# A change to a kernel

A Trainium2 kernel in raw Bass. Each change is traced through the code before it is run; then its result is given, and at the end why.

## The inputs

From the reference program:

~~~python
D_MODEL = 1024
BATCH = 1
SEQ = 1024
DEPTH = 1
DEC_BATCH = 8
DEC_SEQ = 8
PAST_LEN = 1024
PAGE_SIZE = 128
N_HEADS = 8
QK_NOPE = 64
QK_ROPE = 32
V_HEAD = 64
Q_RANK = 384
KV_RANK = 256
MLA_WIDTH = N_HEADS * V_HEAD
QK_SCALE = (QK_NOPE + QK_ROPE) ** -0.5
ROPE_BASE = 10000.0
Q_BLOCK = 128
N_GROUPS = 8
GROUP_DIM = 64
GMLP_WIDTH = N_GROUPS * GROUP_DIM
CHUNK = 128
OFF_KV = Q_RANK
OFF_KR = OFF_KV + KV_RANK
OFF_G = OFF_KR + QK_ROPE
IN_COLS = OFF_G + 2 * GMLP_WIDTH
MIX_WIDTH = MLA_WIDTH + GMLP_WIDTH
D_FF = -(-8 * D_MODEL // (3 * 256)) * 256
EPS = 1e-6
kernel_name = "hymba_mla_gmlp_decoder_step"
_drawn_inputs = setup_inputs
def setup_inputs(seed: int = 0) -> dict:
    key = jax.random.key(seed)
    ks = iter(jax.random.split(key, 32))
    f32 = jnp.float32
    def nrm(shape, scale):
        return jax.random.normal(next(ks), shape, f32) * scale
    def gain(shape):
        return 1.0 + 0.05 * jax.random.normal(next(ks), shape, f32)
    n_pages = PAST_LEN // PAGE_SIZE
    n_used = DEC_BATCH * n_pages
    n_pool = n_used + (n_used + 3) // 4
    page_table = jax.random.permutation(next(ks), n_pool)[:n_used].reshape(DEC_BATCH, n_pages).astype(jnp.int32)
    return {
        "x_prompt": nrm((BATCH, SEQ, D_MODEL), 1.0),
        "x_sample": nrm((DEC_BATCH, DEC_SEQ, D_MODEL), 1.0),
        "cache_ckv": nrm((DEPTH, n_pool, PAGE_SIZE, KV_RANK), 1.0),
        "cache_krope": nrm((DEPTH, n_pool, PAGE_SIZE, QK_ROPE), 1.0),
        "page_table": page_table,
        "norm1_g": gain((DEPTH, D_MODEL)),
        "w_in": nrm((DEPTH, D_MODEL, IN_COLS), D_MODEL ** -0.5),
        "q_norm_g": gain((DEPTH, Q_RANK)),
        "w_q_up": nrm((DEPTH, Q_RANK, N_HEADS * (QK_NOPE + QK_ROPE)), Q_RANK ** -0.5),
        "kv_norm_g": gain((DEPTH, KV_RANK)),
        "w_uk": nrm((DEPTH, KV_RANK, N_HEADS, QK_NOPE), KV_RANK ** -0.5),
        "w_uv": nrm((DEPTH, KV_RANK, N_HEADS, V_HEAD), KV_RANK ** -0.5),
        "v_norm_g": gain((DEPTH, GMLP_WIDTH)),
        "v_norm_b": nrm((DEPTH, GMLP_WIDTH), 0.02),
        "w_spatial": nrm((DEPTH, N_GROUPS, CHUNK, CHUNK), CHUNK ** -0.5),
        "b_spatial": 1.0 + nrm((DEPTH, N_GROUPS, CHUNK), 0.1),
        "out_norm_mla_g": gain((DEPTH, MLA_WIDTH)),
        "out_norm_gmlp_g": gain((DEPTH, GMLP_WIDTH)),
        "w_out": nrm((DEPTH, MIX_WIDTH, D_MODEL), MIX_WIDTH ** -0.5),
        "norm2_g": gain((DEPTH, D_MODEL)),
        "w_gate": nrm((DEPTH, D_MODEL, D_FF), D_MODEL ** -0.5),
        "w_up": nrm((DEPTH, D_MODEL, D_FF), D_MODEL ** -0.5),
        "w_down": nrm((DEPTH, D_FF, D_MODEL), D_FF ** -0.5),
        "final_norm_g": gain((D_MODEL,)),
    }
def setup_inputs(seed=0):
    import zlib
    import numpy as np
    out = dict(_drawn_inputs(seed))
    spreads = {}
    factors = {'v_norm_b': 2.873}
    for name, (base, spread) in spreads.items():
        noise = np.random.default_rng([zlib.crc32(name.encode()), seed]).standard_normal(out[name].shape)
        drawn = base * np.exp(spread * noise) if base else spread * noise
        out[name] = __import__('jax').numpy.asarray(drawn.astype(out[name].dtype))
    for name, factor in factors.items():
        out[name] = (out[name] * factor).astype(out[name].dtype)
    return out
~~~

## The kernel

This version passes the check below. Parts that the changes do not touch are left out, as marked.

~~~python
from contextlib import ExitStack
import concourse.bass as bass
from concourse import mybir
F32 = mybir.dt.float32
F32R = mybir.dt.float32r
I32 = mybir.dt.int32
ALU = mybir.AluOpType
ACT = mybir.ActivationFunctionType
AX = mybir.AxisListType
P = 128
D = 1024
SEQ = 1024
NB, TS = 8, 8
NS = NB * TS
T = SEQ + NS
KD = D // P
H = 8
NOPE, ROPE, VH = 64, 32, 64
QK = NOPE + ROPE
QR, KVR = 384, 256
KQ, KC = QR // P, KVR // P
G, GD = 8, 64
GW = G * GD
KG = GW // P
FF = 2816
NF = FF // P
PAGES, PAGE, POOL = 8, 128, 80
EPS = 1e-6
SCALE = QK ** -0.5
CH = [(0, 384), (384, 384), (768, 320)]
NC = len(CH)
CH1 = [(0, 128), (128, 256), (384, 384), (768, 320)]
J_N1 = 0
J_N2 = J_N1 + len(CH1)
J_N3 = J_N2 + 2 * NC
J_N4 = J_N3 + NC
J_N5 = J_N4 + NC
# ... lines 38 to 45 stand in the diff
N_V, N_SP, N_U, N_IN = 0, 4, 5, 9
N_HEAD = N_IN + KQ + KC + 1
N_OUT = N_HEAD + 2 * PAIRS
N_FF = N_OUT + KD
MIXED = [*range(KG, 2 * KG), *range(KG)]
U_SPLITS, U_LOWS = (3, 4, 5, 6), (4, 5, 6, 7)
SUM_LAG = 3
BODY = 6
# ... lines 54 to 70 left out
def build(nc, d):
    ctx = ExitStack()
    with ctx:
        class Region:
            def __init__(self, start, end=None):
                self.start, self.here, self.end = start, start, end
            def put(self, name, shape, dt=F32):
                n = 4
                for s in shape[1:]:
                    n *= s
                t = nc.alloc_sbuf_tensor_at(name, shape, dt, offset=self.here)
                self.here += (n + 31) // 32 * 32
                assert self.end is None or self.here <= self.end, name
                return t
        small = Region((nc.sbuf_base + 63) // 64 * 64)
        ident = small.put("ident", [P, P])
        ones = small.put("ones", [P, P])
# ... lines 88 to 98 stand in the diff
        bs, bs8 = small.put("bs", [P, G]), small.put("bs8", [NS, G])
        pages = small.put("pages", [1, NB * PAGES], I32)
        mhalf = small.put("mhalf", [P, 1])
        stat6, mv = small.put("stat6", [P, 2, 6]), small.put("mv", [P, 2, 2])
        sums = small.put("sums", [P, 3])
# ... lines 104 to 109 stand in the diff
        W0 = C0 + 4 * T * KD + 1024
        R0 = W0 + 4 * 4096
        assert R0 + 2 * 4096 <= nc.sbuf_usable_end, (R0 + 8192, nc.sbuf_usable_end)
        raw = Region(R0).put("raw", [P, 2, 1024])
        reg = Region(W0, R0)
        wH, wL = [None, None], [None, None]
        for s in range(2):
            wH[s], wL[s] = reg.put(f"w{s}H", [P, 1024], F32R), reg.put(f"w{s}L", [P, 1024], F32R)
        reg = Region(W0, R0)
# ... lines 119 to 122 left out
        reg = Region(A0, B0)
        hH, hL = reg.put("hH", [P, KD, T], F32R), reg.put("hL", [P, KD, T], F32R)
        reg = Region(B0, C0)
# ... lines 126 to 134 left out
        reg = Region(C0, W0)
        uwH, uwL = reg.put("uwH", [P, KD, GW], F32R), reg.put("uwL", [P, KD, GW], F32R)
        reg = Region(B0, C0 - 4 * KG * T)
# ... lines 138 to 141 left out
        PT1 = reg.here
        ckv = reg.put("ckv", [P, KC, T])
        uvH = reg.put("uvH", [P, KC, P], F32R)
        reg = Region(C0, W0)
# ... lines 146 to 149 left out
        reg = Region(A0, B0)
        kH, kL = reg.put("kH", [P, 2, SEQ], F32R), reg.put("kL", [P, 2, SEQ], F32R)
        qH, qL = reg.put("qH", [P, 2, SEQ], F32R), reg.put("qL", [P, 2, SEQ], F32R)
        hvH, hvL = reg.put("hvH", [P, 8, P], F32R), reg.put("hvL", [P, 8, P], F32R)
        prob = reg.put("prob", [P, prob_at(8)])
        KR0 = reg.here
# ... lines 156 to 174 stand in the diff
        sqm = reg.put("sqm", [P, KG, 384])
        ukT = Region(R0).put("ukT", [NOPE, H, KVR])
        reg = Region(A0, B0)
        mH, mL = reg.put("mH", [P, 2 * KG, T], F32R), reg.put("mL", [P, 2 * KG, T], F32R)
        sq2 = Region(B0).put("sq2", [P, 3, T])
        x2 = Region(C0, W0).put("x2", [P, KD, T])
        reg = Region(B0, C0)
        h2H, h2L = reg.put("h2H", [P, KD, T], F32R), reg.put("h2L", [P, KD, T], F32R)
        sq3 = Region(B0).put("sq3", [P, 10, 384])
        reg = Region(A0, B0)
# ... lines 185 to 190 left out
        ps = ctx.enter_context(nc.psum_tensor("ps", [P, 8, 512], F32))
# ... lines 192 to 194 left out
        def sem(name):
            return ctx.enter_context(nc.semaphore(name))
        ld_norm1, ld_const, ld_cs, ld_uk, ld_uv = (
            sem(n) for n in ("ld_norm1", "ld_const", "ld_cs", "ld_uk", "ld_uv"))
        ld_x = [sem(f"ld_x{c}") for c in range(len(CH1))]
        ld_x2 = [sem(f"ld_x2_{j}") for j in range(4)]
        raw_full = [sem(f"raw_full{s}") for s in range(2)]
        cp_full = [sem(f"cp_full{s}") for s in range(CB)]
        out_v, out_ckv, out_kr, out_y = sem("out_v"), sem("out_ckv"), sem("out_kr"), sem("out_y")
        made, made_r, sp_masked, split_seen, split_hi, split_lo = (
            sem(n) for n in ("made", "made_r", "sp_masked", "split_seen", "split_hi", "split_lo"))
        nm_sq, nm_sum, nm_pick, nm_column, nm_mean, nm_pow, nm_diag, nm_spread = (
            sem("nm_" + n) for n in ("sq", "sum", "pick", "column", "mean", "pow", "diag", "spread"))
        n1_x, n1_hi, n1_lo = (sem("n1_" + n) for n in ("x", "hi", "lo"))
        v_ready, v_gelu, v_b1, v_b2, v_ve, v_rv, v_n1, v_n2, v_fin, v_hi, v_lo = (
            sem("v_" + n) for n in ("ready", "gelu", "b1", "b2", "ve", "rv", "n1", "n2", "fin", "hi", "lo"))
        sp_ready, sp_free = sem("sp_ready"), sem("sp_free")
# ... lines 212 to 222 stand in the diff
        t_ready, t_hi, t_free, pv_x, o_free = (sem(n) for n in ("t_ready", "t_hi", "t_free", "pv_x", "o_free"))
        q4_ready, q4_e = sem("q4_ready"), sem("q4_e")
        s4_ready, s4_mk, s4_mx, s4_nm, s4_exp, s4_rc = (
            sem("s4_" + n) for n in ("ready", "mk", "mx", "nm", "exp", "rc"))
        t4_ready, t4_a, t4_b, t4_new, pv4, o4_tok, o4_ready, o4, a4, a4_e = (
            sem(n) for n in ("t4_ready", "t4_a", "t4_b", "t4_new", "pv4", "o4_tok", "o4_ready", "o4", "a4", "a4_e"))
        n3_x = sem("n3_x")
        m_hi, m_lo, w_ready, w_free = sem("m_hi"), sem("m_lo"), sem("w_ready"), sem("w_free")
        n4_sq, n4_added = sem("n4_sq"), sem("n4_added")
        h2_x, h2_hi, h2_lo = sem("h2_x"), sem("h2_hi"), sem("h2_lo")
        gu_ready, f_silu, f_act, f_hi, f_lo, dn_ready, y_free = (
            sem(n) for n in ("gu_ready", "f_silu", "f_act", "f_hi", "f_lo", "dn_ready", "y_free"))
        n5_sq, n5_add, n5_x = sem("n5_sq"), sem("n5_add"), sem("n5_x")
# ... lines 236 to 238 left out
        CONST = 16 * len(const_loads)
# ... lines 240 to 243 left out
        def _(sp_):
            def piece(n, src, width=1024):
                if n >= 2:
                    sp_.wait_ge(split_lo, n - 1)
                sp_.dma_start(raw[:, n % 2, 0:width], src).then_inc(raw_full[n % 2], 16)
# ... lines 249 to 252 left out
            for t, name in ((ident, "ident"), (g1, "g1")):
                sp_.dma_start(t[:, :], d[name]).then_inc(ld_norm1, 16)
# ... lines 255 to 260 left out
            for t, name in const_loads:
                full = tuple(slice(None) for _ in t.shape)
                sp_.dma_start(t[full], d[name]).then_inc(ld_const, 16)
# ... lines 264 to 267 left out
            sp_.wait_ge(v_fin, NT)
            sp_.dma_start(d["v_out"], vs[0:NS, :]).then_inc(out_v, 16)
            sp_.dma_start(cs[:, :], d["cs"]).then_inc(ld_cs, 16)
            for m in range(KQ + KC + 1):
                piece(N_IN + m, d["w_in"][m])
            for p in range(PAIRS):
                piece(N_HEAD + 2 * p, d["w_qk"][p])
                piece(N_HEAD + 2 * p + 1, d["w_uv"][p], KC * P)
                if p == 0:
                    sp_.wait_ge(n2_x, KQ * NC + KC * NC)
# ... lines 278 to 318 stand in the diff
                    j = m - 2
                    sp_.dma_start(x2[:, 2 * j:2 * j + 2, :], d["x"][:, 2 * j:2 * j + 2, :]).then_inc(ld_x2[j], 16)
                piece(N_OUT + m, d["w_out"][m])
            with sp_.Fori(0, NF // 2) as i:
                for j in range(BODY):
                    n = N_FF + j
                    sp_.wait_ge(split_lo, BODY * i + (n - 1))
                    src = d["w_ff"][bass.ds(BODY * i + j, 1), :, :].rearrange("a p n -> (a p) n")
                    sp_.dma_start(raw[:, n % 2, :], src).then_inc(raw_full[n % 2], 16)
            for c, (c0, n) in enumerate(CH):
                for k in (0, KD // 2):
                    half = slice(k, k + KD // 2)
                    sp_.wait_ge(n5_x, KD * c + k + KD // 2)
                    sp_.dma_start(d["y"][:, half, c0:c0 + n], x2[:, half, c0:c0 + n]).then_inc(out_y, 16)
            sp_.wait_ge(out_v, 16)
            sp_.wait_ge(out_ckv, 16)
            sp_.wait_ge(out_kr, 16)
            sp_.wait_ge(out_y, 2 * 16 * NC)
        @block.gpsimd
        def _(pool):
            def split(n, hi, lo, width=1024, turns=0, i=0):
                r = raw[:, n % 2, 0:width]
                pool.wait_ge(raw_full[n % 2], 16 * (n // 2 + 1) + 8 * turns * i)
                if turns:
                    pool.sem_inc(split_seen, 1)
                pool.tensor_scalar(hi, r, 1.0, 0.0, ALU.mult, ALU.add).then_inc(split_hi, 1)
                if lo is not None:
                    pool.wait_ge(split_hi, n + 1 + turns * i)
                    pool.tensor_tensor(lo, r, hi, ALU.subtract).then_inc(split_lo, 1)
            def power(j):
                pool.wait_ge(nm_mean, j + 1)
                pool.tensor_tensor(rt[:, j % 4, :], ms[:, j % 4, :], mhalf[:, :].broadcast_to((P, 3)),
                                   ALU.pow).then_inc(nm_pow, 1)
# ... lines 352 to 415 left out
            def head_pieces(p):
                if p < 2:
                    pool.wait_ge(z_ready, NC * (KQ + KC + 1 if p else KQ + KC))
                else:
                    pool.wait_ge(gen_ready, GEN * (p - 1))
# ... lines 421 to 424 left out
                split(N_HEAD + 2 * p + 1, uvH[:, :, :].rearrange(flat), uvL[:, :, :].rearrange(flat), KC * P)
            def query_lo(p):
                for hh in range(2):
                    for c, (c0, n) in enumerate(CH):
# ... lines 429 to 436 stand in the diff
                    n = P * (qt + 1)
                    row = prob[:, prob_at(qt):prob_at(qt) + n]
                    pool.wait_ge(s_rc, r + 1)
                    pool.tensor_tensor(row, row, rsm[:, r % 4:r % 4 + 1].broadcast_to((P, n)),
                                       ALU.mult).then_inc(s_pn, 1)
# ... lines 442 to 448 stand in the diff
            head_pieces(1)
            normalise(0)
            for u in range(UNITS):
                p = u // 4
                if u % 4 == 3 and u < UNITS - 1:
                    query_lo(p + 1)
                if u < UNITS - 1:
# ... lines 456 to 467 stand in the diff
                if m >= 3:
                    add_squares(m - 2)
            add_squares(KD - 2)
            def ff_pieces(first, i, after_h2):
# ... lines 472 to 515 left out
        def _(pe):
            def mm3(out, wh, wl, xh, xl, start, stop):
                nc.tensor.matmul(out, wh, xh, start=start, stop=False)
                nc.tensor.matmul(out, wh, xl, start=False, stop=False)
                return nc.tensor.matmul(out, wl, xh, start=False, stop=stop)
# ... lines 521 to 539 left out
            for t in range(NT):
# ... lines 541 to 548 left out
                cols = slice(P * t, P * t + m)
# ... lines 550 to 562 left out
            def spatial():
                pe.wait_ge(split_lo, N_U)
                pe.wait_ge(v_lo, NT - 1)
                for g in range(G):
# ... lines 567 to 572 left out
                    cols = slice(GD * g, GD * g + GD)
# ... lines 574 to 582 left out
            for t in range(NT + 2):
                if t < NT:
# ... lines 585 to 589 left out
                    cols = slice(P * t, P * t + m)
# ... lines 591 to 661 left out
            def values(p):
# ... lines 663 to 666 left out
                pe.wait_ge(split_lo, N_HEAD + 2 * p + 2)
                for j in range(2):
                    for x in range(4):
                        cols = slice(P * (4 * j + x), P * (4 * j + x) + P)
# ... lines 671 to 674 left out
            def score(u, qi):
                p, hh, blk = u // 4, u // 2 % 2, u % 2
                if u % 4 == 0 and qi < 2:
                    pe.wait_ge(gen_free, GEN * (p + 1) - 2 * (1 - qi))
                pe.wait_ge(q_lo, 2 * NC * p + NC * hh + (4 * blk + qi) // 3 + 1)
                if u == 0 and qi == 0:
                    pe.wait_ge(kr_lo, 2)
                    pe.wait_ge(made_r, 2)
                r, qt = 4 * u + qi, 4 * blk + qi
                if r >= 2:
                    pe.wait_ge(s_exp, r - 1)
                q = slice(P * qt, P * qt + P)
# ... lines 687 to 694 stand in the diff
                blk = u % 2
                nk = 4 * (blk + 1)
                def turn(kt):
                    x = tr_count(u) + kt
# ... lines 699 to 731 left out
            def sample_queries():
                pe.wait_ge(ld_uk, 16)
                pe.wait_ge(q_s, H)
                pe.wait_ge(s_exp, 4 * UNITS)
                for r in range(KC):
                    for h in range(H):
                        last = nc.tensor.matmul(ps[:, r, NS * h:NS * h + NS], ukT[:, h, P * r:P * r + P],
                                                qs[0:NOPE, :, h, :], start=True, stop=True)
# ... lines 740 to 772 stand in the diff
                pe.wait_ge(s4_exp, g + 1)
                if g:
                    pe.wait_ge(t4_a, g)
                    pe.wait_ge(t4_b, g)
                else:
                    pe.wait_ge(o_free, UNITS)
# ... lines 779 to 781 left out
                nc.tensor.transpose(ps[0:NS, 3 * (g % 2) + 2, NS:NS + P], sp[:, g % 2, NEW:NEW + NS],
                                    ident[:, :]).then_inc(t4_ready, 1)
            def sample_product(g):
                pe.wait_ge(t4_a, g + 1)
                pe.wait_ge(t4_b, g + 1)
                pe.wait_ge(t4_new, g + 1)
                bank = 3 * (g % 2) + 2
# ... lines 789 to 796 left out
            def sample_latents(g):
                pe.wait_ge(o4_tok, g + 1)
                if g == 3:
                    pe.wait_ge(o4, KC)
                for r in range(KC):
                    last = nc.tensor.transpose(ps[:, g % 3, P * r:P * r + P], otok[:, g, P * r:P * r + P],
                                               ident[:, :])
                last.then_inc(o4_ready, 1)
# ... lines 805 to 820 left out
            sample_product(0)
            sum_squares(J_N3 + 1, 1, sqm, KG, CH[1][1])
            sample_turn(1)
            spread(J_N3, 0, CH[0][1])
# ... lines 825 to 834 stand in the diff
            sample_product(3)
            sample_latents(3)
            pe.wait_ge(o4, KC * DUOS)
            pe.wait_ge(ld_uv, 16)
# ... lines 839 to 853 left out
            for m in range(KD):
                s = m % 2
                pe.wait_ge(split_lo, N_OUT + m + 1)
# ... lines 857 to 932 left out
        def _(act):
            def hi(out, x, scale=1.0):
                return nc.scalar.activation(out, x, ACT.Copy, scale=scale)
# ... lines 936 to 990 left out
            def move(q):
# ... lines 992 to 995 left out
                hi(out, ps[:, q % 4, 0:n]).then_inc(z_free, 1)
# ... lines 997 to 1003 left out
            def hi2(j):
# ... lines 1005 to 1007 left out
                hi(out[:, :, c0:c0 + n], x[:, :, c0:c0 + n]).then_inc(n2_hi, 1)
# ... lines 1009 to 1014 left out
            for q in range(9, 12):
                move(q)
            for q in range(12, 15):
                move(q)
# ... lines 1019 to 1027 stand in the diff
                    act.wait_ge(s_ready, 16 * p)
                if i >= 2:
                    j = 2 * NC * p + i - 2
                    n = CH[(i - 2) % NC][1]
                    if j >= 3:
                        act.wait_ge(q_lo, j - 2)
                        act.wait_ge(q_s, (j - 2) // NC)
                    hi(qt_[0:NOPE, j % 3, 0:n], ps[0:NOPE, i % 4, 0:n]).then_inc(q_nope, 1)
                else:
                    c0 = 512 * i
                    for hh in range(2):
                        hi(kH[0:NOPE, hh, c0:c0 + 512],
                           ps[NOPE * hh:NOPE * hh + NOPE, i % 4, :]).then_inc(gen_hi, 1)
                if i >= 3:
                    query_hi(p, i - 1)
# ... lines 1043 to 1054 stand in the diff
                    hi(hvH[:, 4 * j:4 * j + 4, :].rearrange("p x n -> p (x n)"), ps[:, 4 + j, :]).then_inc(vg_hi, 1)
            def exponential(u, qi):
                r, qt = 4 * u + qi, 4 * (u % 2) + qi
                n, s = P * (qt + 1), r % 4
                act.wait_ge(s_nm, r + 1)
# ... lines 1060 to 1065 left out
            def move_weighed(u):
                p, hh, blk = u // 4, u // 2 % 2, u % 2
                act.wait_ge(pv_x, tr_count(u + 1))
                part = slice(VH * hh, VH * hh + VH)
                hi(aT[part, p, 512 * blk:512 * blk + 512], ps[part, 6 + u % 2, :]).then_inc(o_free, 1)
            def move_turned(u):
                blk = u % 2
                for kt in range(4 * (blk + 1)):
# ... lines 1074 to 1078 left out
                    hi(pTH[:, x % 4, c0:512], ps[:, 4 + x % 2, c0:512]).then_inc(t_hi, 1)
# ... lines 1080 to 1091 left out
            for qi in range(4):
                exponential(0, qi)
            def move_queries():
                act.wait_ge(q4_ready, 1)
                for r in range(KC):
# ... lines 1097 to 1102 stand in the diff
                if u == UNITS - 1:
                    move_queries()
                move_turned(u)
                if u % 4 == 3 and u < UNITS - 1:
                    move_values(p + 1)
            move_weighed(UNITS - 1)
            def sample_exp(g):
                s = g % 2
                act.wait_ge(s4_nm, g + 1)
                if g >= 2:
                    act.wait_ge(t4_ready, g - 1)
                    act.wait_ge(s4_rc, g - 1)
                nc.scalar.activation(sp[:, s, :], psf[:, 1536 * s:1536 * s + NEW + NS], ACT.Exp,
                                     bias=nmx[:, s:s + 1], scale=SCALE,
                                     accum_out=sm[:, s:s + 1]).then_inc(s4_exp, 1)
            def move_sample_turned(g):
                act.wait_ge(t4_ready, g + 1)
                if g:
                    act.wait_ge(pv4, g)
                hi(spT[:, 0:4, :].rearrange("p j n -> p (j n)"), ps[:, 6, :]).then_inc(t4_a, 1)
            def move_sample_product(g):
                act.wait_ge(pv4, g + 1)
                act.wait_ge(s4_rc, g + 1)
                hi(otok[:, g, :], ps[:, 3 * (g % 2) + 2, KVR:2 * KVR],
                   rsm[:, g % 2:g % 2 + 1]).then_inc(o4_tok, 1)
            def squares3(c):
                c0, n = CH[c]
                if c:
                    act.wait_ge(nm_sum, J_N3 + c)
                squares(J_N3 + c, sqm[:, :, 0:n], aT[:, :, c0:c0 + n])
            act.wait_ge(o_free, UNITS)
            squares3(0)
            sample_exp(0)
            move_sample_turned(0)
            sample_exp(1)
            squares3(1)
# ... lines 1139 to 1148 stand in the diff
            squares3(NC - 1)
            for c, (c0, n) in enumerate(CH):
                for k in MIXED:
                    x, gain = (aT, g_mla) if k < KG else (gT, g_gmlp)
                    if c == NC - 1 and k == 0:
                        act.wait_ge(n3_x, NC)
                    hi(mH[:, k, c0:c0 + n], x[:, k % KG, c0:c0 + n],
                       gain[:, k % KG:k % KG + 1]).then_inc(m_hi, 1)
# ... lines 1157 to 1165 left out
            def hi4(c):
                c0, n = CH[c]
                for k in range(KD):
                    j = KD * c + k
                    act.wait_ge(h2_x, j + 1)
                    hi(h2H[:, k, c0:c0 + n], htmp[:, j % 4, 0:n]).then_inc(h2_hi, 1)
# ... lines 1172 to 1199 left out
        def _(dve):
# ... lines 1201 to 1317 left out
            def low2(j):
                c0, n = CH[j % NC]
                x, h, lo = (cq, cqH, cqL) if j < NC else (ckv, ckH, ckL)
# ... lines 1321 to 1327 left out
            def rope_key(c):
                c0, n = CH[c]
                b = (NC * (KQ + KC) + c) % 4
                cols = slice(c0, c0 + n)
                nc.vector.tensor_tensor(kr[NOPE:QK, cols], ps[NOPE:QK, b, 0:n], cs[NOPE:QK, cols],
                                        ALU.mult).then_inc(kr_a, 1)
                if c:
                    dve.wait_ge(kr_ok, c)
                nc.vector.tensor_tensor(qr2[NOPE:QK, 0:n], ps[QK:P, b, 0:n], cs[QK:P, cols],
                                        ALU.mult).then_inc(kr_a, 1)
                dve.wait_ge(kr_a, 2 * c + 2)
                nc.vector.tensor_tensor(kr[NOPE:QK, cols], kr[NOPE:QK, cols], qr2[NOPE:QK, 0:n],
                                        ALU.add).then_inc(kr_ok, 1)
            for j in range(NC, 2 * NC):
                norm2(j)
            dve.wait_ge(ld_cs, 16)
            dve.wait_ge(z_ready, NC * (KQ + KC + 1))
            rope_key(0)
            rope_key(1)
# ... lines 1347 to 1353 stand in the diff
                if i >= 2:
# ... lines 1355 to 1376 stand in the diff
                        dve.wait_ge(gen_hi, 4 * p + 2 * i + hh + 1)
                        ins = nc.vector.tensor_tensor(kL[0:NOPE, hh, c0:c0 + 512],
                                                      ps[NOPE * hh:NOPE * hh + NOPE, i % 4, :],
                                                      kH[0:NOPE, hh, c0:c0 + 512], ALU.subtract)
                    ins.then_inc(gen_free, 1)
            def move_values(p):
                flat = "p x n -> p (x n)"
                for j in range(2):
                    dve.wait_ge(vg_hi, 2 * p + j + 1)
                    nc.vector.tensor_tensor(hvL[:, 4 * j:4 * j + 4, :].rearrange(flat), ps[:, 4 + j, :],
                                            hvH[:, 4 * j:4 * j + 4, :].rearrange(flat),
                                            ALU.subtract).then_inc(vg_free, 1)
            def invert(r):
# ... lines 1390 to 1397 left out
                if qi == 3:
                    qt = 4 * (u % 2) + 3
# ... lines 1400 to 1402 left out
            def maximum(u, qi):
                r, qt = 4 * u + qi, 4 * (u % 2) + qi
# ... lines 1405 to 1442 left out
            def sample_max(g):
                s = g % 2
                new = psf[:, 1536 * s + NEW:1536 * s + NEW + NS]
                dve.wait_ge(s4_ready, g + 1)
                nc.vector.tensor_tensor(new, new, smask[:, g, :], ALU.add).then_inc(s4_mk, 1)
                dve.wait_ge(s4_mk, g + 1)
                nc.vector.tensor_reduce(mx[:, s:s + 1], psf[:, 1536 * s:1536 * s + NEW + NS], AX.X,
                                        ALU.max).then_inc(s4_mx, 1)
                dve.wait_ge(s4_mx, g + 1)
                nc.vector.tensor_scalar(nmx[:, s:s + 1], mx[:, s:s + 1], -SCALE, None,
                                        ALU.mult).then_inc(s4_nm, 1)
            def sample_sum(g):
                s = g % 2
                dve.wait_ge(s4_exp, g + 1)
                if g >= 2:
                    dve.wait_ge(o4_tok, g - 1)
                nc.vector.reciprocal(rsm[:, s:s + 1], sm[:, s:s + 1]).then_inc(s4_rc, 1)
            def move_sample_turned(g):
                dve.wait_ge(t4_ready, g + 1)
                if g:
                    dve.wait_ge(pv4, g)
                nc.vector.tensor_copy(spT[:, 4:8, :].rearrange("p j n -> p (j n)"), ps[:, 7, :]).then_inc(t4_b, 1)
                nc.vector.tensor_copy(spT[0:NS, PAGES, :],
                                      ps[0:NS, 3 * (g % 2) + 2, NS:NS + P]).then_inc(t4_new, 1)
            def move_latents(g):
                dve.wait_ge(o4_ready, g + 1)
                for r in range(KC):
                    out = olat[:, r, :].rearrange("p (h b t) -> p b h t", h=H, b=NB)[:, 2 * g:2 * g + 2, :, :]
                    nc.vector.tensor_copy(out, ps[:, g % 3, P * r:P * r + P].rearrange(
                        "p (b h t) -> p b h t", b=2, h=H)).then_inc(o4, 1)
            dve.wait_ge(s_pn, 3 * UNITS)
            dve.wait_ge(s_pd, UNITS)
            def scale_heads(c, bank):
                c0, n = CH[c]
                dve.wait_ge(nm_spread, J_N3 + c + 1)
                x = aT[:, :, c0:c0 + n]
                nc.vector.tensor_tensor(x, x, ps[:, bank, 0:n].unsqueeze(1).broadcast_to((P, KG, n)),
                                        ALU.mult).then_inc(n3_x, 1)
# ... lines 1481 to 1483 left out
            sample_max(1)
            factors(J_N3, 0, GW, CH[0][1])
            sample_sum(1)
            move_sample_turned(1)
# ... lines 1488 to 1502 stand in the diff
                    x, gain = (aT, g_mla) if k < KG else (gT, g_gmlp)
                    if c == 0 and k == 0:
                        factors(J_N3 + NC - 1, 6, GW, CH[NC - 1][1])
                    if c == NC - 1 and k == 0:
                        scale_heads(NC - 1, 6)
                    dve.wait_ge(m_hi, 2 * KG * c + j + 1)
                    nc.vector.scalar_tensor_tensor(mL[:, k, c0:c0 + n], x[:, k % KG, c0:c0 + n],
                                                   gain[:, k % KG:k % KG + 1], mH[:, k, c0:c0 + n],
                                                   ALU.mult, ALU.subtract).then_inc(m_lo, 1)
            def columns4(c):
                columns(J_N4 + c, 4 + c, D, CH[c][1], picked)
            for m in range(KD):
                dve.wait_ge(ld_x2[m // 2], 16)
                for c, (c0, n) in enumerate(CH):
# ... lines 1517 to 1519 left out
                    nc.vector.tensor_tensor(x, x, ps[:, q % 4, 0:n], ALU.add).then_inc(w_free, 1)
# ... lines 1521 to 1593 left out
def kernel(**inputs):
# ... lines 1595 to 1600 left out
    arr = {"x": x.T.reshape(KD, P, T).transpose(1, 0, 2)}
# ... lines 1602 to 1617 left out
    arr["bs8"] = np.tile(a["b_spatial"][0][:, :TS].T, (NB, 1))
# ... lines 1619 to 1626 left out
    arr["w_uvr"] = a["w_uv"][0].reshape(KC, P, GW).transpose(1, 0, 2)
    pool = a["cache_ckv"].shape[1]
    rec = np.zeros((pool, P, REC), f)
    ckv = a["cache_ckv"][0]
# ... lines 1631 to 1637 stand in the diff
    down = a["w_down"][0].reshape(NF, P, D)
    arr["w_ff"] = np.stack([gate[0::2], up[0::2], gate[1::2], up[1::2], down[0::2], down[1::2]],
                           1).reshape(3 * NF, P, 1024)
    for name, key, k in (("g1", "norm1_g", KD), ("gq", "q_norm_g", KQ), ("gkv", "kv_norm_g", KC),
                         ("g_mla", "out_norm_mla_g", KG), ("g_gmlp", "out_norm_gmlp_g", KG),
                         ("g2", "norm2_g", KD)):
        arr[name] = _by_tile(a[key][0], k)
# ... lines 1645 to 1648 left out
    cs = np.zeros((P, T), f)
    cs[NOPE:QK] = np.tile(np.cos(ang), (2, 1))
# ... lines 1651 to 1676 left out
~~~

## The check

Each version is built for the chip and then run in the instruction-level simulator with its race detector on. The run must end, and the outputs must be finite and agree with the reference within bounds. A version can fail by a data race, a semaphore race, a deadlock, NaN or inf, wrong values, a read of memory that it has not written, or a refusal by the build. The simulator fills memory that was never written with NaN and refuses most reads of bytes that still belong to an earlier tile.

## Change 1, to the kernel above

~~~diff
--- before.py
+++ after.py
@@ -38,8 +38,9 @@
 NT = 9
 PAIRS = H // 2
 UNITS = 4 * PAIRS
-REC = 2 * KVR
-CB = 4
+REC = 2 * KVR + ROPE
+BLOCKS = P // ROPE
+CB = 6
 DUOS = NB // 2
 NEW = PAGES * PAGE
 GEN = 2 * NC + 2
@@ -88,11 +89,7 @@
         cmask, cmaskR = small.put("cmask", [P, P]), small.put("cmaskR", [P, P], F32R)
         identR = small.put("identR", [P, P], F32R)
         smask = small.put("smask", [P, DUOS, NS])
-        qr2 = small.put("qr2", [P, 384])
         diag = small.put("diag", [P, 3, P])
-        rope0 = small.here
-        cs = small.put("cs", [P, T])
-        vgb = Region(rope0).put("vgb", [P, 2, GW])
         g1, gq, gkv = small.put("g1", [P, KD]), small.put("gq", [P, KQ]), small.put("gkv", [P, KC])
         g_mla, g_gmlp = small.put("g_mla", [P, KG]), small.put("g_gmlp", [P, KG])
         g2, gf = small.put("g2", [P, KD]), small.put("gf", [P, KD])
@@ -104,6 +101,10 @@
         ms, rt = small.put("ms", [P, 4, 3]), small.put("rt", [P, 4, 3])
         ve, rv, ssq = (small.put(n, [P, 4]) for n in ("ve", "rv", "ssq"))
         mx, nmx, sm, rsm = (small.put(n, [P, 4]) for n in ("mx", "nmx", "sm", "rsm"))
+        qr2 = small.put("qr2", [P, 384])
+        rope0 = small.here = (small.here + 63) // 64 * 64
+        cs = small.put("cs", [P, T])
+        vgb = Region(rope0).put("vgb", [P, 2, GW])
         A0 = (small.here + 63) // 64 * 64
         B0 = A0 + 8 * T * KD + 1024
         C0 = B0 + 8 * T * KD
@@ -156,19 +157,20 @@
         kr = reg.put("kr", [P, T])
         qt_ = reg.put("qt", [P, 3, 384])
         qs = reg.put("qs", [P, NB, H, TS])
-        reg = Region(A0, KR0)
+        reg = Region(rope0, KR0)
         cp2, cp3 = reg.put("cp2", [P, PAGES, REC]), reg.put("cp3", [P, PAGES, REC])
-        assert reg.here == A0 + 4 * 8 * SEQ
+        assert reg.here <= A0 + 4 * 8 * SEQ
+        cp4 = reg.put("cp4", [P, PAGES, REC])
         sp = reg.put("sprob", [P, 2, NEW + NS])
-        cpr2, cpr3 = reg.put("cpr2", [P, PAGES, PAGE]), reg.put("cpr3", [P, PAGES, PAGE])
         otok = Region(KR0 + 4 * T, B0).put("otok", [P, DUOS, KVR])
-        cpr0, cpr1 = (Region(PT1 + 4 * T * r).put(f"cpr{r}", [P, PAGES, PAGE]) for r in range(KC))
-        cpr = [cpr0, cpr1, cpr2, cpr3]
-        cp1 = Region(C0 + 4 * KG * T, W0).put("cp1", [P, PAGES, REC])
+        qr4 = Region(PT1, PT1 + 4 * SEQ).put("qr4", [P, NB, NS])
+        cp1 = Region(C0 + 4 * KG * T, W0 - 1024).put("cp1", [P, PAGES, REC])
+        cp5 = Region(W0 - 1024, R0).put("cp5", [P, PAGES, REC])
         reg = Region(B0, PT0)
-        olat = reg.put("olat", [P, KC, 512])
-        cp = [reg.put("cp0", [P, PAGES, REC]), cp1, cp2, cp3]
+        cp0 = reg.put("cp0", [P, PAGES, REC])
+        cp = [cp0, cp1, cp2, cp3, cp4, cp5]
         qlat, ctok = reg.put("qlat", [P, KC, 512]), reg.put("ctok", [NS, KVR])
+        olat = Region(PT1 + 4 * T, PT1 + 4 * T + 4 * SEQ).put("olat", [P, KC, 512])
         reg = Region(PT0, PT1)
         uvr = reg.put("uvr", [P, KC, GW])
         spT = reg.put("spT", [P, PAGES + 1, P])
@@ -212,11 +214,10 @@
         u_ready, u_gelu, u_g, u_sq, u_ve, u_rv, u_gn, u_tr, u_out = (
             sem("u_" + n) for n in ("ready", "gelu", "g", "sq", "ve", "rv", "gn", "tr", "out"))
         z_ready, z_free = sem("z_ready"), sem("z_free")
-        kr_a, kr_ok, kr_hi, kr_lo = sem("kr_a"), sem("kr_ok"), sem("kr_hi"), sem("kr_lo")
+        kr_a, kr_ok, kr_two, kr_hi, kr_lo = (sem("kr_" + n) for n in ("a", "ok", "two", "hi", "lo"))
         n2_x, n2_hi, n2_lo = (sem("n2_" + n) for n in ("x", "hi", "lo"))
         gen_ready, gen_free, gen_hi = sem("gen_ready"), sem("gen_free"), sem("gen_hi")
-        q_nope, q_cos, q_rope, q_hi, q_lo, q_s = (
-            sem("q_" + n) for n in ("nope", "cos", "rope", "hi", "lo", "s"))
+        q_nope, q_hi, q_lo, q_s = (sem("q_" + n) for n in ("nope", "hi", "lo", "s"))
         vg_ready, vg_hi, vg_free = sem("vg_ready"), sem("vg_hi"), sem("vg_free")
         s_ready, s_mx, s_nm, s_exp, s_rc, s_pn, s_pd = (
             sem("s_" + n) for n in ("ready", "mx", "nm", "exp", "rc", "pn", "pd"))
@@ -278,41 +279,37 @@
                     sp_.dma_start(d["ckv_out"], ckv[:, :, :]).then_inc(out_ckv, 16)
                     sp_.wait_ge(kr_ok, NC)
                     sp_.dma_start(d["kr_out"], kr[NOPE:QK, :]).then_inc(out_kr, 16)
-            for m in range(2):
-                piece(N_OUT + m, d["w_out"][m])
             def page_numbers(b):
                 return [sp_.value_load(pages[0:1, b * PAGES + j:b * PAGES + j + 1], min_val=0,
                                        max_val=POOL - 1) for j in range(PAGES)]
-            def fetch(b, numbers, latents=True, ropes=True):
+            def fetch(b, numbers):
                 for j, page in enumerate(numbers):
-                    if latents:
-                        src = d["cache"][bass.ds(page, 1), :, :].rearrange("a p n -> (a p) n")
-                        sp_.dma_start(cp[b % CB][:, j, :], src).then_inc(cp_full[b % CB], 16)
-                    if ropes:
-                        src = d["cache_r"][bass.ds(page, 1), :, :].rearrange("a p n -> (a p) n")
-                        sp_.dma_start(cpr[b % CB][NOPE:QK, j, :], src).then_inc(cp_full[b % CB], 16)
+                    src = d["cache"][bass.ds(page, 1), :, :].rearrange("a p n -> (a p) n")
+                    sp_.dma_start(cp[b % CB][:, j, :], src).then_inc(cp_full[b % CB], 16)
+            sp_.wait_ge(ld_const, CONST)
+            early = range(6)
+            numbers = {b: page_numbers(b) for b in early}
+            sp_.wait_ge(split_lo, N_OUT)
+            sp_.dma_start(ukT[:, :, :], d["w_ukT"]).then_inc(ld_uk, 16)
             sp_.wait_ge(gen_ready, GEN * PAIRS)
-            sp_.wait_ge(ld_const, CONST)
-            fetch(0, page_numbers(0), ropes=False)
-            sp_.wait_ge(split_lo, N_OUT + 2)
-            sp_.dma_start(ukT[:, :, :], d["w_ukT"]).then_inc(ld_uk, 16)
+            fetch(0, numbers[0])
             sp_.wait_ge(vg_ready, 2 * PAIRS)
-            fetch(1, page_numbers(1), ropes=False)
-            sp_.wait_ge(out_ckv, 16)
-            sp_.wait_ge(n2_lo, 2 * NC)
-            for b in range(2):
-                fetch(b, page_numbers(b), latents=False)
+            for b in (1, 5):
+                fetch(b, numbers[b])
             sp_.wait_ge(s_ready, 4 * UNITS)
-            for b in range(2, CB):
-                fetch(b, page_numbers(b), ropes=False)
+            for b in (2, 3):
+                fetch(b, numbers[b])
             sp_.wait_ge(pv_x, tr_count(UNITS))
-            for b in range(2, CB):
-                fetch(b, page_numbers(b), latents=False)
+            fetch(4, numbers[4])
             sp_.dma_start(uvr[:, :, :], d["w_uvr"]).then_inc(ld_uv, 16)
-            for b in range(CB, NB):
-                numbers = page_numbers(b)
-                sp_.wait_ge(pv4, (b - CB) // 2 + 1)
-                fetch(b, numbers)
+            late = {b: page_numbers(b) for b in range(NB) if b not in early}
+            numbers.update(late)
+            sp_.wait_ge(pv4, 1)
+            for b in (6, 7):
+                fetch(b, numbers[b])
+            sp_.wait_ge(q4_ready, 1)
+            for m in range(2):
+                piece(N_OUT + m, d["w_out"][m])
             sp_.wait_ge(m_lo, 2 * KG * NC)
             for m in range(2, KD):
                 if m < 6:
@@ -429,8 +426,8 @@
                         j = 2 * NC * p + NC * hh + c
                         n = min(n, SEQ - c0)
                         pool.wait_ge(q_hi, j + 1)
-                        pool.tensor_tensor(qL[0:QK, hh, c0:c0 + n], qt_[0:QK, j % 3, 0:n],
-                                           qH[0:QK, hh, c0:c0 + n], ALU.subtract).then_inc(q_lo, 1)
+                        pool.tensor_tensor(qL[:, hh, c0:c0 + n], qt_[:, j % 3, 0:n],
+                                           qH[:, hh, c0:c0 + n], ALU.subtract).then_inc(q_lo, 1)
             def normalise(u):
                 for qi in range(3):
                     r, qt = 4 * u + qi, 4 * (u % 2) + qi
@@ -442,7 +439,7 @@
             head_pieces(0)
             pool.wait_ge(split_lo, N_HEAD + 2)
             pool.wait_ge(kr_hi, 2)
-            pool.tensor_tensor(kL[NOPE:QK, 1, :], kr[NOPE:QK, 0:SEQ], kH[NOPE:QK, 1, :],
+            pool.tensor_tensor(kL[NOPE:P, 1, :], kr[NOPE:P, 0:SEQ], kH[NOPE:P, 1, :],
                                ALU.subtract).then_inc(kr_lo, 1)
             pool.wait_ge(kr_lo, 2)
             query_lo(0)
@@ -456,12 +453,12 @@
                     normalise(u + 1)
                 if u % 4 == 3 and p + 2 < PAIRS:
                     head_pieces(p + 2)
-                if UNITS - 4 <= u < UNITS - 2:
-                    pool.wait_ge(gen_ready, GEN * PAIRS)
-                    m = u - (UNITS - 4)
-                    split(N_OUT + m, wH[m % 2][:, :], wL[m % 2][:, :])
-            for j in range(NC):
-                power(J_N3 + j)
+            power(J_N3)
+            power(J_N3 + 1)
+            pool.wait_ge(pv4, DUOS - 1)
+            for m in range(2):
+                split(N_OUT + m, wH[m % 2][:, :], wL[m % 2][:, :])
+            power(J_N3 + 2)
             for m in range(2, KD):
                 pool.wait_ge(w_ready, NC * (m - 1))
                 split(N_OUT + m, wH[m % 2][:, :], wL[m % 2][:, :])
@@ -687,8 +684,8 @@
                 for c0 in range(0, P * (qt + 1), 512):
                     n = min(512, P * (qt + 1) - c0)
                     out = ps[:, 2 * (r % 2) + c0 // 512, :]
-                    last = mm3(out[:, 0:n], qH[0:QK, hh, q], qL[0:QK, hh, q], kH[0:QK, hh, c0:c0 + n],
-                               kL[0:QK, hh, c0:c0 + n], True, c0 + n <= P * qt)
+                    last = mm3(out[:, 0:n], qH[:, hh, q], qL[:, hh, q], kH[:, hh, c0:c0 + n],
+                               kL[:, hh, c0:c0 + n], True, c0 + n <= P * qt)
                 last = nc.tensor.matmul(out[:, n - P:n], identR[:, :], cmaskR[:, :], start=False, stop=True)
                 last.then_inc(s_ready, 1)
             def weigh(u):
@@ -740,33 +737,46 @@
                 last.then_inc(q4_ready, 1)
                 for r in range(KC):
                     last = nc.tensor.transpose(ps[0:NS, 2, P * r:P * r + P], ckv[:, r, SEQ:T], ident[:, :])
+                for k in (NOPE, QK):
+                    r = slice(k, k + ROPE)
+                    for j in range(BLOCKS):
+                        last = nc.tensor.matmul(ps[ROPE * j:ROPE * j + ROPE, 3, :], ident[r, r],
+                                                qs[r, :, :, :].rearrange("p b h t -> p (b h t)"),
+                                                start=k == NOPE, stop=k == QK)
                 last.then_inc(q4_ready, 1)
             def sample_scores(g):
                 for b in (2 * g, 2 * g + 1):
-                    pe.wait_ge(cp_full[b % CB], 2 * 16 * PAGES * (b // CB + 1))
+                    pe.wait_ge(cp_full[b % CB], 16 * PAGES * (b // CB + 1))
                 if g == 0:
-                    pe.wait_ge(q4_e, 3)
+                    pe.wait_ge(q4_e, 4)
                 elif g == 1:
                     pe.wait_ge(t_free, tr_count(UNITS))
                 else:
                     pe.wait_ge(s4_exp, g - 1)
-                    pe.wait_ge(t4_new, g - 1)
+                    pe.wait_ge(o4_tok, g - 1)
                     pe.wait_ge(n3_x, 2)
                 bank = 3 * (g % 2)
-                for r in range(3):
+                for r in range(KC):
                     for part in range(2):
-                        pg = slice(4 * part, 4 * part + 4)
                         for i in range(2):
                             b = 2 * g + i
-                            q = slice(NS * b, NS * b + NS)
-                            w = qlat[:, r, q] if r < 2 else qs[NOPE:QK, b, :, :].rearrange("p h t -> p (h t)")
-                            x = cp[b % CB][:, pg, P * r:P * r + P] if r < 2 else cpr[b % CB][NOPE:QK, pg, :]
+                            nc.tensor.matmul(ps[NS * i:NS * i + NS, bank + part, :].rearrange("p (g n) -> p g n", g=4),
+                                             qlat[:, r, NS * b:NS * b + NS],
+                                             cp[b % CB][:, 4 * part:4 * part + 4, P * r:P * r + P],
+                                             start=r == 0, stop=False)
+                for part in range(2):
+                    for j in range(BLOCKS):
+                        k, n = slice(ROPE * j, ROPE * j + ROPE), slice(ROPE * j, ROPE * j + ROPE)
+                        for i in range(2):
+                            b = 2 * g + i
                             out = ps[NS * i:NS * i + NS, bank + part, :].rearrange("p (g n) -> p g n", g=4)
-                            nc.tensor.matmul(out, w, x, start=r == 0, stop=r == 2)
+                            nc.tensor.matmul(out[:, :, n], qr4[k, b, :],
+                                             cp[b % CB][k, 4 * part:4 * part + 4, 2 * KVR:REC],
+                                             start=False, stop=j == BLOCKS - 1)
                 for r in range(3):
                     w = (qlat[:, r, 2 * NS * g:2 * NS * g + 2 * NS] if r < 2 else
-                         qs[NOPE:QK, 2 * g:2 * g + 2, :, :].rearrange("p b h t -> p (b h t)"))
-                    x = ckv[:, r, SEQ:T] if r < 2 else kr[NOPE:QK, SEQ:T]
+                         qs[NOPE:P, 2 * g:2 * g + 2, :, :].rearrange("p b h t -> p (b h t)"))
+                    x = ckv[:, r, SEQ:T] if r < 2 else kr[NOPE:P, SEQ:T]
                     last = nc.tensor.matmul(ps[:, bank + 2, 0:NS], w, x, start=r == 0, stop=r == 2)
                 last.then_inc(s4_ready, 1)
             def sample_turn(g):
@@ -825,10 +835,10 @@
             sample_product(1)
             spread(J_N3 + 1, 1, CH[1][1])
             sample_scores(2)
+            sample_scores(3)
             sample_turn(2)
+            sample_latents(0)
             sample_product(2)
-            sample_scores(3)
-            sample_latents(0)
             sample_latents(1)
             sample_turn(3)
             sample_latents(2)
@@ -1019,9 +1029,12 @@
                 squares2(q - 12 + NC)
             for j in range(2 * NC):
                 hi2(j)
-            act.wait_ge(kr_ok, NC)
+            for c, (c0, n) in enumerate(CH):
+                act.wait_ge(kr_ok, c + 1)
+                hi(kr[QK:P, c0:c0 + n], kr[NOPE:QK, c0:c0 + n]).then_inc(kr_two, 1)
+            act.wait_ge(kr_two, NC)
             for hh in range(2):
-                hi(kH[NOPE:QK, hh, :], kr[NOPE:QK, 0:SEQ]).then_inc(kr_hi, 1)
+                hi(kH[NOPE:P, hh, :], kr[NOPE:P, 0:SEQ]).then_inc(kr_hi, 1)
             def move_gen(p, i):
                 act.wait_ge(gen_ready, GEN * p + i + 1)
                 if i == 0 and p:
@@ -1043,12 +1056,12 @@
             def query_hi(p, i):
                 j = 2 * NC * p + i - 2
                 hh, (c0, n) = (i - 2) // NC, CH[(i - 2) % NC]
-                act.wait_ge(q_rope, j + 1)
+                act.wait_ge(gen_free, GEN * p + i + 1)
                 n = min(n, SEQ - c0)
-                hi(qH[0:QK, hh, c0:c0 + n], qt_[0:QK, j % 3, 0:n]).then_inc(q_hi, 1)
+                hi(qH[:, hh, c0:c0 + n], qt_[:, j % 3, 0:n]).then_inc(q_hi, 1)
                 if c0 + n == SEQ:
-                    hi(qs[0:QK, :, 2 * p + hh, :],
-                       qt_[0:QK, j % 3, n:n + NS].rearrange("p (b t) -> p b t", b=NB)).then_inc(q_s, 1)
+                    hi(qs[:, :, 2 * p + hh, :],
+                       qt_[:, j % 3, n:n + NS].rearrange("p (b t) -> p b t", b=NB)).then_inc(q_s, 1)
             def move_values(p):
                 for j in range(2):
                     act.wait_ge(vg_ready, 2 * p + j + 1)
@@ -1097,6 +1110,8 @@
                     hi(qlat[:, r, :].rearrange("p (b h t) -> p b h t", b=NB, h=H),
                        ps[:, r, :].rearrange("p (h b t) -> p b h t", b=NB, h=H)).then_inc(q4_e, 1)
                 act.wait_ge(q4_ready, 2)
+                act.wait_ge(out_ckv, 16)
+                hi(qr4[:, :, :].rearrange("p b n -> p (b n)"), ps[:, 3, :]).then_inc(q4_e, 1)
                 hi(ctok[:, :], ps[0:NS, 2, 0:KVR]).then_inc(q4_e, 1)
             for u in range(UNITS):
                 p = u // 4
@@ -1139,10 +1154,12 @@
             move_sample_product(0)
             move_sample_turned(1)
             move_sample_product(1)
-            for g in range(2, DUOS):
-                sample_exp(g)
-                move_sample_turned(g)
-                move_sample_product(g)
+            sample_exp(2)
+            move_sample_turned(2)
+            sample_exp(3)
+            move_sample_product(2)
+            move_sample_turned(3)
+            move_sample_product(3)
             act.wait_ge(a4, 1)
             hi(aT[:, :, SEQ:T], ps[:, 2, 0:KG * NS].rearrange("p (k n) -> p k n", k=KG)).then_inc(a4_e, 1)
             act.wait_ge(a4_e, 1)
@@ -1347,7 +1364,7 @@
             low2(2 * NC - 1)
             rope_key(2)
             dve.wait_ge(kr_hi, 1)
-            nc.vector.tensor_tensor(kL[NOPE:QK, 0, :], kr[NOPE:QK, 0:SEQ], kH[NOPE:QK, 0, :],
+            nc.vector.tensor_tensor(kL[NOPE:P, 0, :], kr[NOPE:P, 0:SEQ], kH[NOPE:P, 0, :],
                                     ALU.subtract).then_inc(kr_lo, 1)
             def move_gen(p, i):
                 dve.wait_ge(gen_ready, GEN * p + i + 1)
@@ -1355,22 +1372,12 @@
                     j = 2 * NC * p + i - 2
                     c0, n = CH[(i - 2) % NC]
                     cols = slice(c0, c0 + n)
-                    x = qt_[NOPE:QK, j % 3, 0:n]
                     if j >= 3:
                         dve.wait_ge(q_lo, j - 2)
                         dve.wait_ge(q_s, (j - 2) // NC)
-                    nc.vector.tensor_tensor(x, ps[NOPE:QK, i % 4, 0:n], cs[NOPE:QK, cols],
-                                            ALU.mult).then_inc(q_cos, 1)
                     dve.wait_ge(q_nope, j + 1)
-                    if j:
-                        dve.wait_ge(q_rope, j)
-                    else:
-                        dve.wait_ge(kr_ok, NC)
-                    nc.vector.tensor_tensor(qr2[NOPE:QK, 0:n], ps[QK:P, i % 4, 0:n], cs[QK:P, cols],
+                    nc.vector.tensor_tensor(qt_[NOPE:P, j % 3, 0:n], ps[NOPE:P, i % 4, 0:n], cs[NOPE:P, cols],
                                             ALU.mult).then_inc(gen_free, 1)
-                    dve.wait_ge(gen_free, GEN * p + i + 1)
-                    dve.wait_ge(q_cos, j + 1)
-                    nc.vector.tensor_tensor(x, x, qr2[NOPE:QK, 0:n], ALU.add).then_inc(q_rope, 1)
                 else:
                     c0 = 512 * i
                     for hh in range(2):
@@ -1488,15 +1495,17 @@
             scale_heads(0, 0)
             factors(J_N3 + 1, 1, GW, CH[1][1])
             scale_heads(1, 1)
-            for g in range(2, DUOS):
-                sample_max(g)
-                sample_sum(g)
-                if g == DUOS - 1:
-                    move_latents(0)
-                    move_latents(1)
-                move_sample_turned(g)
-            for g in range(2, DUOS):
-                move_latents(g)
+            dve.wait_ge(out_ckv, 16)
+            sample_max(2)
+            sample_sum(2)
+            sample_max(3)
+            move_sample_turned(2)
+            move_latents(0)
+            sample_sum(3)
+            move_latents(1)
+            move_sample_turned(3)
+            move_latents(2)
+            move_latents(3)
             dve.wait_ge(a4, 1)
             for c, (c0, n) in enumerate(CH):
                 for j, k in enumerate(MIXED):
@@ -1631,7 +1640,8 @@
     rec[:, :, 0:KVR] = ckv.transpose(0, 2, 1).reshape(pool, KC, P, PAGE).transpose(0, 2, 1, 3).reshape(pool, P, KVR)
     rec[:, :, KVR:2 * KVR] = ckv
     arr["cache"] = rec
-    arr["cache_r"] = a["cache_krope"][0].transpose(0, 2, 1)
+    rec[:, :, 2 * KVR:REC] = a["cache_krope"][0].reshape(pool, BLOCKS, ROPE, ROPE).transpose(0, 1, 3, 2).reshape(
+        pool, P, ROPE)
     arr["pages"] = a["page_table"].reshape(1, NB * PAGES)
     arr["w_out"] = _pieces(a["w_out"][0], 2 * KG)
     gate, up = _pieces(a["w_gate"][0], KD), _pieces(a["w_up"][0], KD)
~~~

### Trace

1. Hunks in order.
- Constants: `REC` 512 to 544, `BLOCKS` = 4, `CB` 4 to 6.
- Small region: `qr2`, `cs`, `vgb` move to its end.
- Overlays: cp0 to cp5, `qr4`, `olat`, `qlat`, `ctok`, `sprob`; the cpr buffers go.
- Semaphores: `kr_two` added; `q_cos`, `q_rope` removed.
- SP: pages fetched in a new order; w_out pieces 0 and 1 later.
- Pool: `query_lo` and kL on more partitions; splits N_OUT+0, +1 behind `pv4`.
- PE: K=128 scores; `qr4` matmuls in bank 3; block-wise rope scores; scores(3) earlier.
- ACT: duplicate key, `query_hi`, `qr4` move, sample order.
- DVE: kL, one multiply for the query rope, sample order.
- Host: rope columns join `rec`.

2. Space. `cs` takes 4352 B = 68·64. With `rope0` rounded to 64, A0 = round64(S-4352)+4352 = round64(S), the same A0 as before. `vgb` is 4096 B, under `cs`'s 4352. The total does not grow.

3. Overlay arithmetic. One cp is 8·544·4 = 17408 B. cp2 and cp3 end at rope0+34816 = A0+30464, which meets the assert (32768). cp4 ends at A0+47872 and sprob (8704) at A0+56576. KR0 is A0+32768+8192+18432 = A0+59392, so they fit. W0 = C0+35840; cp1 is C0+17408 to C0+34816 = W0-1024; cp5 is W0-1024 to W0+16384 = R0. Both fill their limits exactly. In B0, cp0+qlat+ctok is 22528 B where 25600 stood.

4. Who still uses those bytes when the DMAs write? cp2 and cp3 cover `cs`, kH, kL, qH and part of qL; `sp_.wait_ge(s_ready, 4 * UNITS)` follows the last score, which waited `q_lo`, thus `q_hi`, thus `gen_free`, the last read of `cs`. cp4 covers hvH, hvL and prob; it waits `pv_x`, `tr_count(UNITS)`. sprob lies in prob, and exp(0) follows `o_free, UNITS`. cp5 covers wH and wL; it waits `vg_ready, 2 * PAIRS`, and pair weights were used before. The neighbours of its low 1024 B and of cp0's first 4096 B are in left-out lines.

5. ckv overlay. `qr4` takes PT1..+2048, inside `ckv[:,0,0:512]`; `olat` takes +4352..+8448, exactly `ckv[:,1,0:1024]`. Later reads use `ckv[:, r, SEQ:T]`, at +4096..4352 and +8448..8704: untouched. The output DMA is closed by `act.wait_ge(out_ckv, 16)` and DVE's `dve.wait_ge(out_ckv, 16)` before the olat writes.

6. raw and ukT. ukT fills all 8192 B of raw. Its DMA waits `split_lo, N_OUT`. Pieces N_OUT+0 and +1 overwrite it after `q4_ready, 1`, which is raised by the last matmul reading ukT; the Trainium skill says matmuls complete in program order. The `raw_full` order of pieces is kept. The pool overwrites cp5 by splits only after `pv4, DUOS - 1` = 3, meaning product(2), the last user of batches 4 and 5.

7. Page semaphores. Each page raises `cp_full[b % 6]` by 16: 128 per batch. Scores(0) to (2) wait 128 on slots 0 to 5; scores(3) waits 256 on slots 0 and 1. Can the refill satisfy the first wait? Fetches 6 and 7 come after `pv4, 1`, past both 128 waits and the last reads of cp0 and cp1. Closed.

8. Registers. `numbers` holds 6·8 = 48 page values on SP at once, where 8 were held before. The text has no register limit, and the Trainium skill does not say one. The late 16 are loaded only after the early fetches, so the peak is 48. This stays a residual risk.

9. Query rope arithmetic. DVE writes `qt_[NOPE:P]` = ps·cs, keeping a (64-95) and b (96-127) apart. The key is duplicated in `kr[QK:P]`, so K=128 gives nope + a·k + b·k, the same as (a+b)·k. Rows 96-127 of kH come from ACT, kL hh=0 from DVE and hh=1 from the pool; both kL writers wait `kr_hi`, which follows `kr_two, NC`. The ACT copy starts at partition 64 and writes at 96, 32 lanes, SBUF to SBUF.

10. qt slots and waits. At j=0, i=2, ACT raises `q_nope`, DVE waits it, writes, and raises `gen_free` to 3; `query_hi` waits GEN·0+3. For p=3, i=7: 8·3+8 = 32 = GEN·4. Reuse at j=5 waits q_lo 3 and q_s 1, covering slot 2's use at j=2. ACT reading its own nope write is ordered through DVE's `q_nope` wait. The removed `q_cos` and `q_rope` have no remaining printed waiter. `qr2` is still guarded in `rope_key` by `kr_ok`.

11. `qr4`. For k=64 each j writes quadrant j of bank 3 with start; k=96 accumulates with stop. Start clears only its own quadrant, so the four do not disturb each other. Result: four copies of a+b, columns b, h, t. Bank 3 was freed by `s_exp, 4 * UNITS`. ACT raises `q4_e` 2+1+1 = 4, matching PE's wait. Bank 3 is rewritten by scores(1), after that wait.

12. Rope scores. The host stores partition 32j+dim, column token, for token block j; PE uses `qr4[k]` with `cp[k, pages, 512:544]` into columns 32j..32j+31 of each page: correct mapping, [64,4,32] on both sides. r=0 starts all 512 columns per half, so the rest accumulates. Only j=3 has stop, but the Trainium skill's PSUM page says `last_mm` has no effect. `arr["cache"] = rec` holds the same array that is filled afterwards.

13. Row tiles. Blocks j=0..3 use row tiles 0, 32, 64, 96 and write the same bank and quadrants back to back; so do k=64 and k=96 in step 11. The Trainium skill's PSUM page says different row tiles in one bank × quadrant collide on silicon. No semaphore stands between these. Whether the simulator's detector sees it within one in-order engine is not shown by the code. This does not close; in values the order is right.

14. Sample order, g=2 and 3. Scores(2) (banks 0-2) waits o4_tok 1 and n3_x 2; scores(3) (banks 3-5) waits s4_exp 2 and o4_tok 2, after product(1) was read from bank 5. Turn(2) waits s4_exp 3, which frees bank 0 for latents(0). Latents(1) uses bank 1; latents(2) uses bank 2 after o4_tok 3; latents(3) uses bank 0 after `o4, KC`. exp(3) overwrites sp slot 1 after t4_ready 2 and sm after s4_rc 2; sum(3) overwrites rsm slot 1 after o4_tok 2.

15. Deadlock? PE: scores 2, scores 3, turn 2, latents 0, product 2, latents 1, turn 3. ACT: exp 2, turned 2, exp 3, product 2, turned 3. DVE: max 2, sum 2, max 3, turned 2, latents 0, sum 3. ACT's exp(3) needs max(3), which needs scores(3) and stands behind sum(2), which needs exp(2). Product(2) needs both turned(2). Sum(3) needs exp(3). No cycle. The pool's `power(J_N3 + 2)` waits behind pv4 3; the printed DVE order places its factors after the latents, so product(2) does not need it. SP's pieces need only pv4 1 and q4_ready 1.

16. Weighing. No certain fault follows. The remaining risks are row tiles sharing a bank (a B if modelled), then 48 live registers (an H). The riskiest new overlay is `qr4`/`olat` over ckv, closed by the `out_ckv` waits. The forecast is a pass.

Verdict before the run: it passes the check (chance of passing: 80 in 100).

### Result

The version failed with a data race.

~~~text
PsumBankConflict: PSUM bank conflict (core 0): PE WRITE(ps) and the earlier PE WRITE(ps) both use PSUM bank 3, partitions 0-31, and nothing orders them: the earlier instruction is PE instruction #2359 and engine PE is only synchronized with PE instructions through #2331. PSUM collision: two Tensor Engine matmuls from different row tiles (stationary operands at SBUF partitions 64 and 96, tiling mode 32x32) write the same PSUM bank quadrant (partitions 0-31 and 0-31) without ordering. The PE array runs different row tiles of one tiling mode concurrently; on trn2 this is NRT error 1004 (PSUM_COLLISION) at 4 or more fp32 columns per matmul and silently wrong sums at 1-2 columns.
Prior Instruction I-4762 :  PE Matmult out=[dt.float32@ps_set+1536:[[4096, 32], [1, 512]]] in=[dt.float32@qs_126_set+32768:[[512, 32], [1, 512]], dt.float32@ident_49_set+8256:[[128, 32], [1, 32]]] start_tensor_calc=True stop_tensor_calc=False tile_size=(32, 32) tile_position=(64, 0) 
Current Instruction I-4766 :  PE Matmult out=[dt.float32@ps_set+1536:[[4096, 32], [1, 512]]] in=[dt.float32@qs_126_set+49152:[[512, 32], [1, 512]], dt.float32@ident_49_set+12384:[[128, 32], [1, 32]]] start_tensor_calc=False stop_tensor_calc=True tile_size=(32, 32) tile_position=(96, 0) 
~~~

## Trying a fix

Step 13 found it. I-4762 and I-4766 are step 11's `k = NOPE` and `k = QK` matmuls for j=0: row tiles 64 and 96, bank 3, partitions 0-31. The copies can share one full-height row tile; the rope scores' four row tiles, the same slip, need completion waits.

~~~diff
--- before.py
+++ after.py
@@ -224,6 +224,6 @@
         t_ready, t_hi, t_free, pv_x, o_free = (sem(n) for n in ("t_ready", "t_hi", "t_free", "pv_x", "o_free"))
         q4_ready, q4_e = sem("q4_ready"), sem("q4_e")
-        s4_ready, s4_mk, s4_mx, s4_nm, s4_exp, s4_rc = (
-            sem("s4_" + n) for n in ("ready", "mk", "mx", "nm", "exp", "rc"))
+        s4_ready, s4_mk, s4_mx, s4_nm, s4_exp, s4_rc, s4_row = (
+            sem("s4_" + n) for n in ("ready", "mk", "mx", "nm", "exp", "rc", "row"))
         t4_ready, t4_a, t4_b, t4_new, pv4, o4_tok, o4_ready, o4, a4, a4_e = (
             sem(n) for n in ("t4_ready", "t4_a", "t4_b", "t4_new", "pv4", "o4_tok", "o4_ready", "o4", "a4", "a4_e"))
@@ -739,8 +739,7 @@
                     last = nc.tensor.transpose(ps[0:NS, 2, P * r:P * r + P], ckv[:, r, SEQ:T], ident[:, :])
                 for k in (NOPE, QK):
-                    r = slice(k, k + ROPE)
                     for j in range(BLOCKS):
-                        last = nc.tensor.matmul(ps[ROPE * j:ROPE * j + ROPE, 3, :], ident[r, r],
-                                                qs[r, :, :, :].rearrange("p b h t -> p (b h t)"),
+                        last = nc.tensor.matmul(ps[ROPE * j:ROPE * j + ROPE, 3, :], ident[:, k:k + ROPE],
+                                                qs[:, :, :, :].rearrange("p b h t -> p (b h t)"),
                                                 start=k == NOPE, stop=k == QK)
                 last.then_inc(q4_ready, 1)
@@ -765,13 +764,17 @@
                                              cp[b % CB][:, 4 * part:4 * part + 4, P * r:P * r + P],
                                              start=r == 0, stop=False)
-                for part in range(2):
-                    for j in range(BLOCKS):
-                        k, n = slice(ROPE * j, ROPE * j + ROPE), slice(ROPE * j, ROPE * j + ROPE)
+                for j in range(BLOCKS):
+                    if j:
+                        pe.wait_ge(s4_row, (BLOCKS - 1) * g + j)
+                    k, n = slice(ROPE * j, ROPE * j + ROPE), slice(ROPE * j, ROPE * j + ROPE)
+                    for part in range(2):
                         for i in range(2):
                             b = 2 * g + i
                             out = ps[NS * i:NS * i + NS, bank + part, :].rearrange("p (g n) -> p g n", g=4)
-                            nc.tensor.matmul(out[:, :, n], qr4[k, b, :],
-                                             cp[b % CB][k, 4 * part:4 * part + 4, 2 * KVR:REC],
-                                             start=False, stop=j == BLOCKS - 1)
+                            last = nc.tensor.matmul(out[:, :, n], qr4[k, b, :],
+                                                    cp[b % CB][k, 4 * part:4 * part + 4, 2 * KVR:REC],
+                                                    start=False, stop=j == BLOCKS - 1)
+                    if j < BLOCKS - 1:
+                        last.then_inc(s4_row, 1)
                 for r in range(3):
                     w = (qlat[:, r, 2 * NS * g:2 * NS * g + 2 * NS] if r < 2 else
~~~

With all 128 rows, the `ident` columns still select rows 64-95 and 96-127 of the fully written `qs`, and both passes use row tile 0. Per group `s4_row` rises three times and is waited at 3g+1, 3g+2 and 3g+3, always after its increment. The semaphore total returns to that of the passing kernel. Left are a hidden overlay race, the 48 page values, and the detector's view of the single increment per block; a pass is more likely. Chance of passing: 77 in 100.

The patched version passed the check.

The run confirms that the two repairs together pass the check; the patched version was not run on a chip. They cure the fault: the copies now share one row tile, and `s4_row` makes each rope block wait for the one before. The message named the copies alone, so no run proves the rope hunk by itself. The semaphore total does not return to that of the passing kernel, as was said before the run: `kr_two` and `s4_row` are added and `q_cos` and `q_rope` removed, but `cp_full` grows from four to six with `CB`, so the total is two higher. Given up is the overlap of successive rope blocks on PE; the records, six buffers and early fetches stay.

## Why change 1 failed

The deciding rule is in the Trainium skill's PSUM page: different row tiles of one tiling mode may not access one bank × quadrant at once, and software must order them. Before the change the only rope rows were `NOPE:QK`, one row tile, so no second tile of that mode met it. The fault is real on the chip too: the page reports error 1004 for such writes at four or more columns.

The trace in hindsight. Step 13 found the pattern and cited the rule, then left it open, and step 16 ranked it as a remaining risk. It treated detection "within one in-order engine" as unknown. The PSUM page leaves the ordering of exactly this pair to software, and the result counts the bank conflict as a data race. The printed slices 64:96 and 96:128 into `ps[..., 3, :]` were enough to forecast a failure.

Step 11 was wrong to call the bank 3 sequence sound: it tested start and stop and the quadrants of different j, not the two k passes into one quadrant. Step 12 also concluded from the start flags alone that the rope scores accumulate; its mapping was right. Step 13's closing remark that "in values the order is right" was false, since nothing ordered those writes, and so was step 16's "No certain fault follows".

Step 8's worry over 48 page values is not borne out: the patched version keeps those loads and passes.

To carry over. When matmuls from different row tiles of one tiling mode write one PSUM bank and quadrant, whether or not they accumulate and even at disjoint columns, check for a completion wait or an explicit drain between the row tiles; PE queue order and correct start and stop flags do not suffice.
